# A change to a kernel

A Trainium2 kernel in raw Bass. Each change is traced through the code before it is run; then its result is given, and at the end why.

## The inputs

From the reference program:

~~~python
D_MODEL = 1024
BATCH = 1
SEQ = 512
DEPTH = 2
MIX_W = 768
XATT_HEADS = 4
XATT_DH = 64
XATT_W = XATT_HEADS * XATT_DH
MEM_LEN = 256
CONV_K = 3
ML_HEADS = 6
ML_DH = MIX_W // ML_HEADS
CHUNK = 128
D_IN_CONV = 3 * MIX_W + XATT_W
D_IN_MLSTM = 4 * MIX_W + 2 * ML_HEADS + XATT_W
N_CONV = (DEPTH + 1) // 2
N_MLSTM = DEPTH // 2
N_EXPERTS = 32
N_GROUPS = 8
EXPERTS_PER_GROUP = N_EXPERTS // N_GROUPS
TOP_K = 2
D_FF = 512
MOE_BLOCK = 128
ALPHA = (2.0 * DEPTH) ** 0.25
BETA = (8.0 * DEPTH) ** -0.25
LN_EPS = 1e-5
kernel_name = "hybrid_conv_mlstm_xattn_moe_deepnorm"
_drawn_inputs = setup_inputs
def setup_inputs(seed: int = 0) -> dict:
    key = jax.random.key(seed)
    ks = jax.random.split(key, 20)
    f32 = jnp.float32
    nrm = lambda k, s, sc: jax.random.normal(k, s, f32) * sc
    gate_i = nrm(ks[5], (N_MLSTM, ML_HEADS), 0.1)
    gate_f = jax.random.uniform(ks[6], (N_MLSTM, ML_HEADS), f32, 3.0, 6.0)
    return {
        "x": nrm(ks[0], (BATCH, SEQ, D_MODEL), 1.0),
        "mem": nrm(ks[1], (BATCH, MEM_LEN, D_MODEL), 1.0),
        "conv_w_in": nrm(ks[2], (N_CONV, D_MODEL, D_IN_CONV), D_MODEL ** -0.5),
        "conv_w": nrm(ks[3], (N_CONV, CONV_K, MIX_W), CONV_K ** -0.5),
        "mlstm_w_in": nrm(ks[4], (N_MLSTM, D_MODEL, D_IN_MLSTM), D_MODEL ** -0.5),
        "mlstm_gate_b": jnp.concatenate([gate_i, gate_f], axis=-1),
        "mlstm_norm_g": 1.0 + nrm(ks[7], (N_MLSTM, MIX_W), 0.02),
        "w_kv_mem": nrm(ks[8], (DEPTH, D_MODEL, 2 * XATT_W), D_MODEL ** -0.5),
        "w_out": nrm(ks[9], (DEPTH, MIX_W + XATT_W, D_MODEL), (MIX_W + XATT_W) ** -0.5 * BETA),
        "ln1_g": 1.0 + nrm(ks[10], (DEPTH, D_MODEL), 0.02),
        "ln1_b": nrm(ks[11], (DEPTH, D_MODEL), 0.02),
        "ln2_g": 1.0 + nrm(ks[12], (DEPTH, D_MODEL), 0.02),
        "ln2_b": nrm(ks[13], (DEPTH, D_MODEL), 0.02),
        "router_w": nrm(ks[14], (D_MODEL, N_EXPERTS), D_MODEL ** -0.5),
        "router_b": nrm(ks[15], (N_EXPERTS,), 0.01),
        "w_gate": nrm(ks[16], (DEPTH, N_EXPERTS, D_MODEL, D_FF), D_MODEL ** -0.5),
        "w_up": nrm(ks[17], (DEPTH, N_EXPERTS, D_MODEL, D_FF), D_MODEL ** -0.5),
        "w_down": nrm(ks[18], (DEPTH, N_EXPERTS, D_FF, D_MODEL), D_FF ** -0.5 * BETA),
    }
def setup_inputs(seed=0):
    import zlib
    import numpy as np
    out = dict(_drawn_inputs(seed))
    spreads = {}
    factors = {'mlstm_norm_g': 3.743}
    for name, (base, spread) in spreads.items():
        noise = np.random.default_rng([zlib.crc32(name.encode()), seed]).standard_normal(out[name].shape)
        drawn = base * np.exp(spread * noise) if base else spread * noise
        out[name] = __import__('jax').numpy.asarray(drawn.astype(out[name].dtype))
    for name, factor in factors.items():
        out[name] = (out[name] * factor).astype(out[name].dtype)
    return out
~~~

## The kernel

This version passes the check below. Parts that the changes do not touch are left out, as marked.

~~~python
import concourse.bass as bass
from concourse import mybir
from contextlib import ExitStack
F32 = mybir.dt.float32
F32R = mybir.dt.float32r
BF16 = mybir.dt.bfloat16
I32 = mybir.dt.int32
U32 = mybir.dt.uint32
ALU = mybir.AluOpType
ACT = mybir.ActivationFunctionType
AX = mybir.AxisListType
P = 128
D_MODEL = 1024
# ... lines 14 to 24 left out
N_EXPERTS = 32
N_GROUPS = 8
PER_GROUP = N_EXPERTS // N_GROUPS
# ... lines 28 to 30 left out
TT = SEQ // P
# ... lines 32 to 39 left out
for _e in range(1, N_EXPERTS):
    STREAM += [("gu", _e, 0), ("gu", _e, 1), ("dn", _e - 1, 0)]
STREAM += [("dn", N_EXPERTS - 1, 0)]
# ... lines 43 to 54 left out
    def then(self, ins):
        ins.then_inc(self.sem, 1)
        self.n += 1
        self.eng.wait_ge(self.sem, self.n)
def build_trunk(nc, x, xT_in, memT_in, conv_slabs, conv_qm, mlstm_w_in, smalls, w_kv_mem, w_out,
                ln1_g, ln1_b, ln2_g, ln2_b, w_pack, out):
    ctx = ExitStack()
    with ctx:
# ... lines 63 to 82 left out
        before = sb("before", [P, P], BF16)
        ones_bf = sb("ones_bf", [P, P], BF16)
        ones_f = sb("ones_f", [P, P])
        ahead = sb("ahead", [P, PER_GROUP, PER_GROUP])
        zero_bf = sb("zero_bf", [P, 1], BF16)
        row_of_block = sb("row_of_block", [P, BLK])
        down_from_32 = sb("down_from_32", [P, N_EXPERTS])
# ... lines 90 to 104 left out
        slot_code = sb("slot_code", [P, TT, 2 + PER_GROUP], BF16)
        pos1 = sb("pos1", [P, TT, N_EXPERTS])
        pos_or_none = sb("pos_or_none", [P, TT, N_EXPERTS])
        tok_of_slot = sb("tok_of_slot", [P, N_GROUPS], U32)
        slot_pos, slot_gate = sb("slot_pos", [P, N_GROUPS, PER_GROUP]), sb("slot_gate", [P, N_GROUPS, PER_GROUP])
        gate_of_expert = sb("gate_of_expert", [P, TT, N_EXPERTS])
        most_rows = sb("most_rows", [1, 1], I32)
        bank = [ctx.enter_context(nc.psum_tensor(f"bank{i}", [P, 512], F32)) for i in range(8)]
# ... lines 113 to 120 left out
        const_ready = sem("const_ready")
# ... lines 122 to 157 left out
        class Attention:
# ... lines 159 to 167 left out
            def pe(self, pe, step, p):
                rows = [slice(64 * j, 64 * j + 64) for j in range(2)]
                if step == "S":
                    if p:
                        pe.wait_ge(self.copied, 4 * p)
                    for t in range(TT):
                        for j in range(2):
                            last = nc.tensor.matmul(self.scores(j, t), self.qmT[rows[j], p, t * P:(t + 1) * P],
                                                    self.kT[rows[j], p, :], start=True, stop=True)
                    last.then_inc(self.scored, 1)
                elif step == "T":
# ... lines 179 to 185 left out
                else:
# ... lines 187 to 189 left out
                    for m in range(MT):
                        for j in range(2):
                            h = 2 * p + j
                            last = nc.tensor.matmul(bank[5][rows[j], :], self.v[:, m, 64 * h:64 * h + 64],
                                                    self.probsT[:, 2 * j + m, :], start=(m == 0), stop=(m == MT - 1))
                    last.then_inc(self.valued, 1)
            def dve(self, dve, step, p):
                if step == "S":
# ... lines 198 to 200 left out
                    for j in range(2):
                        for b in range(2):
                            last = nc.vector.tensor_reduce(self.top[:, 4 * j + 2 * b:4 * j + 2 * b + 2],
                                                           self.banks[j][b][:, :].rearrange("p (t m) -> p t m", t=2),
                                                           AX.X, ALU.max)
# ... lines 206 to 214 left out
                elif step == "T":
# ... lines 216 to 247 left out
        def conv_blocks(ph, pad, onehot, ln_rows):
# ... lines 249 to 276 left out
            script += [("S", 0)] + conv(2) + [("T", 0)] + conv(3)[0:1] + [("V", 0), ("S", 1)] + conv(3)[1:]
            script += conv(4) + [("T", 1)] + conv(5) + [("V", 1)]
# ... lines 279 to 282 left out
            split_script = [("W0", 0), ("X", 0), ("W0", 1)] + [("X", k) for k in range(1, KT)] + [("W", 1)]
# ... lines 284 to 311 left out
                a = sum(z[0] in on_act for z in upto)
                if units[n][0] in on_act:
                    eng.wait_ge(by_act, a)
                else:
                    eng.wait_ge(by_dve, n + 1 - a)
# ... lines 317 to 327 stand in the diff
                then(nc.gpsimd.memset(before[:, :], 1.0))
                then(nc.gpsimd.affine_select(out=before[:, :], in_=before[:, :], compare_op=ALU.is_ge,
                                             fill=0.0, base=-1, pattern=[[1, P]], channel_multiplier=-1))
                iota_f = lambda o, pat, base, cm: then(nc.gpsimd.iota(
                    o, pattern=pat, base=base, channel_multiplier=cm, allow_small_or_imprecise_dtypes=True))
                iota_f(row_of_block[:, :], [[1, BLK]], 0, 0)
                iota_f(down_from_32[:, :], [[-1, N_EXPERTS]], N_EXPERTS, 0)
# ... lines 335 to 345 left out
                then(nc.gpsimd.affine_select(out=ahead[:, :, :], in_=ahead[:, :, :], compare_op=ALU.is_ge,
                                             fill=-1e-37, base=0, pattern=[[-1, PER_GROUP], [1, PER_GROUP]],
# ... lines 348 to 350 left out
                nc.gpsimd.memset(half_of_row[64:128, :], 1.0).then_inc(const_ready, 1)
# ... lines 352 to 378 left out
            def conv_pe(pe):
                pe.wait_ge(const_ready, 1)
                for _ in range(50):
                    nc.tensor.matmul(bank[7][:, 0:P], ones_bf[:, :], ones_bf[:, :], start=True, stop=True)
                n = 0
                for st in script:
                    kind = st[0]
# ... lines 386 to 391 stand in the diff
                            evacuated(pe, n - UB)
                        o = bank[2 + n % UB]
                        if st == ("km", 0, 0):
                            pe.wait_ge(kv_lo, 2)
                        if st == ("vm", 0, 0):
# ... lines 397 to 420 left out
            def conv_act(act):
                n = 0
                for st in split_script:
# ... lines 424 to 438 left out
                    elif kind == "X":
# ... lines 440 to 448 left out
                    elif kind in ("S", "T", "V"):
# ... lines 450 to 466 left out
            def conv_dve(dve):
# ... lines 468 to 470 left out
                dve.wait_ge(const_ready, 1)
                for st in split_script:
# ... lines 473 to 489 left out
                    elif kind == "X":
# ... lines 491 to 499 left out
                    elif kind in ("S", "T", "V"):
                        att.dve(dve, kind, st[1])
                    elif kind in ("xin", "bg"):
# ... lines 503 to 507 left out
                        if kind == "xin":
# ... lines 509 to 513 left out
                            for j in (1, 2):
                                then(nc.vector.scalar_tensor_tensor(cb, ub[:, j:SEQ + j], conv_taps[:, j, f:f + 1],
                                                                    cb, ALU.mult, ALU.add))
# ... lines 517 to 538 left out
        def route_memory(l, at):
            names = (("score", TT, N_EXPERTS), ("both", TT, N_EXPERTS), ("total", TT, 1),
                     ("local", TT, PER_GROUP), ("rest", TT, PER_GROUP))
            mem_l = {n: sb(f"{n}_{l}", [P, *dims], at=at) for n, *dims in names}
            mem_l["onehot"] = sb(f"onehot_{l}", [P, TT, N_GROUPS, SLOTS], BF16, at=at)
            mem_l["taken"] = sb(f"taken_{l}", [P, TT, N_EXPERTS + N_GROUPS], BF16, at=at)
            mem_l["gate_parts"] = sb(f"gate_parts_{l}", [P, TT, 3, PER_GROUP], BF16, at=at)
            return mem_l
        def gates_of_picks(mem_l, ready):
# ... lines 548 to 550 left out
            then(V.tensor_tensor(both[:, :, :], score[:, :, :], taken[:, :, 0:N_EXPERTS], ALU.mult))
            then(V.tensor_reduce(total[:, :, :], both[:, :, :], AX.X, ALU.add))
            then(V.reciprocal(total[:, :, :], total[:, :, :]))
            then(V.tensor_tensor(gate_of_expert[:, :, :], both[:, :, :], total[:, :, :].broadcast_to([P, TT, N_EXPERTS]), ALU.mult))
            then(V.tensor_reduce(local[:, :, :], gate_of_expert[:, :, :].rearrange("p t (g j) -> p t j g", j=PER_GROUP),
                                 AX.X, ALU.add))
# ... lines 557 to 560 left out
        def out_blocks(l, ph, mem_l, pad, ln_rows, conv, xgT0, ln2_rows, xturned, xcopied, stored, indexed):
# ... lines 562 to 564 left out
            ln_g, ln_b = ln_rows[:, 0:D_MODEL], ln_rows[:, D_MODEL:2 * D_MODEL]
            gw, shares, logit = own("gw", 2, KT, N_EXPERTS), own("shares", 2, N_EXPERTS), own("logit", N_EXPERTS)
            sel, rank, best = own("sel", N_EXPERTS), own("rank", N_EXPERTS), own("best", N_EXPERTS)
            lead = own("lead", N_GROUPS, PER_GROUP, PER_GROUP)
            spare = own("spare", 1)
            gsum, gfirst, top = own("gsum", N_GROUPS), own("gfirst", N_GROUPS), own("top", 2)
            slot1, idx_f, most = own("slot1", TT, N_GROUPS), own("idx_f", N_GROUPS), own("most", 3)
# ... lines 572 to 576 left out
            in_ln, a_done, b_done, half_summed, summed = s("in_ln"), s("a"), s("b"), s("half_summed"), s("summed")
# ... lines 578 to 581 left out
            CODES, PICKED, POS_AT = 2 + PER_GROUP, N_EXPERTS + N_GROUPS, 256
# ... lines 583 to 585 left out
            logits_of = lambda t: bank[t % 2][:, 0:N_EXPERTS]
            pos_of = lambda t: bank[t % 2][:, POS_AT:POS_AT + PICKED]
            totals = CODE_BANK[:, POS_AT:POS_AT + PICKED]
            def out_sp(sp):
                if conv:
                    conv["taps_done"](sp)
                for row, dst in ((ln1_g, ln_g), (ln1_b, ln_b)):
                    sp.dma_start(dst[:, :], row[l].unsqueeze(0).broadcast_to([P, D_MODEL])).then_inc(in_ln, 16)
# ... lines 594 to 612 left out
            def out_pe(pe):
                first_ks = range(KT if conv else 6)
                def project(o, n, t, k, first=False):
                    (w_hi, w_lo), (h_hi, h_lo) = ((a[:, k, :] for a in w_half[n]), (a[:, k, t * P:(t + 1) * P] for a in h_half))
                    for i, (a, b) in enumerate(((h_hi, w_hi), (h_lo, w_hi), (h_hi, w_lo))):
                        if first and i == 0:
                            continue
# ... lines 620 to 669 left out
                def count(t):
                    pe.wait_ge(chosen, t + 1)
                    for q in range(t + 1):
                        last = nc.tensor.matmul(pos_of(t), before[:, :] if q == t else ones_bf[:, :],
                                                taken[:, q, :], start=(q == 0), stop=(q == t))
                    last.then_inc(counted, 1)
                def keep_busy(n):
                    pe.wait_ge(summed, 2)
                    for _ in range(n):
                        nc.tensor.matmul(bank[5][:, :], ones_bf[:, :], zero_bf[:, :].broadcast_to([P, 512]), start=True, stop=True)
                def clear_first(h):
# ... lines 681 to 684 left out
                    nc.tensor.matmul(FIRST_BANK[h][:, :], ones_bf[:, :], zero_bf[:, :].broadcast_to([P, 512]), start=True, stop=False)
# ... lines 686 to 697 left out
                else:
                    for _ in range(6):
                        nc.tensor.matmul(bank[7][:, :], ones_bf[:, :], zero_bf[:, :].broadcast_to([P, 512]), start=True, stop=True)
# ... lines 701 to 756 left out
            def code_rows(pe):
                for t in range(TT):
                    pe.wait_ge(marked, t + 1)
                    for g in range(N_GROUPS):
# ... lines 761 to 763 left out
                for q in range(TT):
                    last = nc.tensor.matmul(totals, ones_bf[:, :], taken[:, q, :], start=(q == 0), stop=(q == TT - 1))
                last.then_inc(coded, 1)
            def out_act(act):
# ... lines 768 to 800 left out
                for h in range(2):
# ... lines 802 to 804 left out
                    nc.scalar.copy(xgT0[:, 4 * h:4 * h + 4, :],
                                   FIRST_BANK[h][:, :].rearrange("p (c r) -> p c r", c=4)).then_inc(xcopied, 1)
# ... lines 807 to 809 left out
            def out_dve(dve):
                then = dve_chain.then
                V = nc.vector
                def residual(o, t, n, done):
                    half = x_sb[:, t, n * 512:(n + 1) * 512]
                    V.scalar_tensor_tensor(half, half, ALPHA, o[:, :], ALU.mult, ALU.add).then_inc(done, 1)
# ... lines 816 to 822 left out
                def shift(t):
# ... lines 824 to 826 left out
                    V.scalar_tensor_tensor(xt, xt, m[:, 0:1], ln_g[:, :], ALU.subtract, ALU.mult)
                    dve.wait_ge(std_ready, t + 1)
                    V.reciprocal(m[:, 2:3], m[:, 3:4]).then_inc(inv_ready, 1)
                def scale(t):
                    xt = x_sb[:, t, :]
                    dve.wait_ge(inv_ready, t + 1)
                    V.scalar_tensor_tensor(xt, xt, mv[:, t, 2:3], ln_b[:, :], ALU.mult, ALU.add).then_inc(normed, 1)
                def scale_logits(t):
# ... lines 835 to 838 left out
                    V.scalar_tensor_tensor(logit[:, :], logits_of(t), mv[:, t, 2:3],
                                           shares[:, 1, :], ALU.mult, ALU.add).then_inc(scaled_logit, 1)
                def choose(t):
                    in_groups = lambda a: a.rearrange("p (g j) -> p g j", j=PER_GROUP)
                    dve.wait_ge(scored, t + 1)
                    then(V.tensor_tensor(sel[:, :], score[:, t, :], router_bias, ALU.add))
                    m = in_groups(sel[:, :])
                    then(V.tensor_tensor(lead[:, :, :, :], m.unsqueeze(2).broadcast_to([P, N_GROUPS, PER_GROUP, PER_GROUP]),
                                         m.unsqueeze(3).broadcast_to([P, N_GROUPS, PER_GROUP, PER_GROUP]), ALU.subtract))
                    then(V.tensor_tensor(lead[:, :, :, :], lead[:, :, :, :],
                                         ahead[:, :, :].unsqueeze(1).broadcast_to([P, N_GROUPS, PER_GROUP, PER_GROUP]), ALU.is_gt))
                    then(V.tensor_reduce(in_groups(rank[:, :]), lead[:, :, :, :], AX.X, ALU.add))
                    then(V.scalar_tensor_tensor(best[:, :], rank[:, :], 1.5, sel[:, :], ALU.is_lt, ALU.mult))
                    then(V.tensor_reduce(gsum[:, :], in_groups(best[:, :]), AX.X, ALU.add))
                    then(V.tensor_reduce(top[:, 0:1], gsum[:, :], AX.X, ALU.max))
                    then(V.scalar_tensor_tensor(gfirst[:, :], gsum[:, :], top[:, 0:1], down_from_32[:, 0:N_GROUPS],
                                                ALU.is_equal, ALU.mult))
                    then(V.tensor_reduce(top[:, 1:2], gfirst[:, :], AX.X, ALU.max))
                    then(V.tensor_scalar(gsum[:, :], down_from_32[:, 0:N_GROUPS], top[:, 1:2], None, ALU.is_equal))
                    V.tensor_copy(taken[:, t, N_EXPERTS:PICKED], gsum[:, :])
                    V.scalar_tensor_tensor(in_groups(taken[:, t, 0:N_EXPERTS]), in_groups(rank[:, :]), 1.5,
                                           gsum[:, :].unsqueeze(2).broadcast_to([P, N_GROUPS, PER_GROUP]),
                                           ALU.is_lt, ALU.mult).then_inc(chosen, 1)
                def place(t):
# ... lines 863 to 865 left out
                    then(V.scalar_tensor_tensor(pos1[:, t, :], pos[:, 0:N_EXPERTS], 1.0, taken[:, t, 0:N_EXPERTS], ALU.add, ALU.mult))
                    V.scalar_tensor_tensor(slot1[:, t, :], pos[:, N_EXPERTS:PICKED], 1.0, taken[:, t, N_EXPERTS:PICKED], ALU.add, ALU.mult)
# ... lines 868 to 879 left out
                for m in range(2):
                    last = V.tensor_tensor(gw[:, m, :, :], router_sb, ln1_cols[:, m, l, :].unsqueeze(2).broadcast_to([P, KT, N_EXPERTS]),
# ... lines 882 to 889 left out
                then(V.tensor_reduce(shares[:, :, :], GW_BANK[:, :].rearrange("p (m k e) -> p m e k", m=2, k=KT), AX.X, ALU.add))
                V.scalar_tensor_tensor(gw[:, 0, :, :], shares[:, 0, :].unsqueeze(1).broadcast_to([P, KT, N_EXPERTS]), -1.0 / D_MODEL,
                                       gw[:, 0, :, :], ALU.mult, ALU.add).then_inc(gw_ready, 1)
# ... lines 893 to 895 left out
                dve.wait_ge(in_ln, 32)
# ... lines 897 to 909 left out
                for t in range(TT):
                    V.tensor_reduce(slot_code[:, t, 2:CODES], pos1[:, t, :].rearrange("p (g j) -> p j g", j=PER_GROUP), AX.X, ALU.max)
                    V.tensor_tensor(onehot[:, t, :, :], slot1[:, t, :].unsqueeze(2).broadcast_to([P, N_GROUPS, SLOTS]),
                                    row1_of_slot[:, :].unsqueeze(1).broadcast_to([P, N_GROUPS, SLOTS]),
                                    ALU.is_equal).then_inc(marked, 1)
                dve.wait_ge(coded, 1)
                codes = CODE_BANK[:, 0:N_GROUPS * TT * CODES].rearrange("p (g t c) -> p g t c", t=TT, c=CODES)
                then(V.tensor_reduce(idx_f[:, :], codes[:, :, :, 0:2], AX.XY, ALU.add))
                V.tensor_scalar(tok_of_slot[:, :], idx_f[:, :], -1.0, float(SEQ), ALU.mult, ALU.add).then_inc(indexed, 1)
                then(V.tensor_reduce(slot_pos[:, :, :], codes[:, :, :, 2:CODES].rearrange("p g t c -> p g c t"), AX.X, ALU.add))
                V.tensor_reduce(most[:, 0:1], totals[:, 0:N_EXPERTS], AX.X, ALU.max)
                then(V.tensor_reduce(most[:, 1:2], totals[:, N_EXPERTS:PICKED], AX.X, ALU.max))
                then(V.scalar_tensor_tensor(most[:, 2:3], most[:, 1:2], float(BLK - SLOTS), most[:, 0:1], ALU.add, ALU.max))
# ... lines 923 to 937 left out
        def expert_phase(l, mem_l):
# ... lines 939 to 941 left out
            with ph:
# ... lines 943 to 947 left out
                pick = [x_sb[:, 3, 512 + 256 * i:768 + 256 * i].rearrange("p (j r) -> p j r", j=PER_GROUP) for i in range(2)]
                pad = sb(f"pad_{l}", [P, 2560], at=ph)
                ln_rows = sb(f"ln1_rows_{l}", [P, 2 * D_MODEL], at=ph)
                ln_g, ln_b = ln_rows[:, 0:D_MODEL], ln_rows[:, D_MODEL:2 * D_MODEL]
# ... lines 952 to 961 left out
                picked, xturned, xcopied, gu_done, activated, hid_done = (
                    s("p2_" + n) for n in ("picked", "xturned", "xcopied", "gu_done", "activated", "hid_done"))
                hturned, hcopied, y_done, y_copied = (s("p2_" + n) for n in ("hturned", "hcopied", "y_done", "y_copied"))
                gates_split, gates_coded, gates_read, gated_ready, gturned, gcopied = (
                    s("p2_" + n) for n in ("gates_split", "gates_coded", "gates_read", "gated", "gturned", "gcopied"))
                combined, acc_read, var_ready, std_ready, normed, in_ln = (
                    s("p2_" + n) for n in ("combined", "acc_read", "var", "std", "normed", "in_ln"))
# ... lines 969 to 972 left out
                ln_spread = s("p2_ln_spread")
# ... lines 974 to 976 left out
                X_BANK, H_BANK, GU_BANK, Y_BANK, ACC = bank[0], bank[1], bank[2:4], bank[4:6], bank[6:8]
# ... lines 978 to 980 left out
                LAST = N_EXPERTS - 1
# ... lines 982 to 986 left out
                later_sp, later_pool, later_pe, later_act, later_dve = later_blocks(
                    l, ph, x1_rows, to_rows, ln_g, ln_b, scattered, acc_read)
                out_sp, out_pe, code_rows, out_act, out_dve = out_blocks(
                    l, ph, mem_l, pad, ln_rows, conv, xgT[0], (ln_g, ln_b), xturned, xcopied, stored, indexed)
                with nc.Block() as block:
                    @block.sync
                    def _(sp):
# ... lines 994 to 1004 left out
                        for row, dst in ((ln2_g, ln_g), (ln2_b, ln_b)):
                            sp.dma_start(dst[0:1, :], row[l].unsqueeze(0)).then_inc(in_ln, 16)
# ... lines 1007 to 1020 left out
                        if not last_layer:
# ... lines 1022 to 1024 left out
                            sp.wait_ge(gu_done, 2 * N_EXPERTS)
# ... lines 1026 to 1031 left out
                        for i in range(3):
                            sp.wait_ge(scattered[i], 16 * len(range(i, N_GROUPS, 3)))
# ... lines 1034 to 1039 left out
                    def _(pool):
                        def gather(g):
                            if g >= 3:
                                pool.wait_ge(scattered[g % 3], 16 * (g // 3))
                            nc.gpsimd.indirect_dma_start(xg[g % 3], None, x1_rows,
                                                         bass.IndirectOffsetOnAxis(ap=tok_of_slot[:, g:g + 1], axis=0),
                                                         bounds_check=SEQ - 1, oob_is_err=False
# ... lines 1047 to 1060 stand in the diff
                                                         bass.IndirectOffsetOnAxis(ap=tok_of_slot[:, g:g + 1], axis=0),
                                                         xg[g % 3], None, bounds_check=SEQ - 1, oob_is_err=False
                                                         ).then_inc(scattered[g % 3], 16)
                            if g + 3 < N_GROUPS:
                                gather(g + 3)
                        later_pool(pool)
                    @block.tensor
                    def _(pe):
                        def turn_rows(k):
                            q, h = k // 2, k % 2
                            g = q // 2
                            if k == 2 or k % 4 == 0:
                                pe.wait_ge(gathered[g % 3], 16 * (g // 3 + 1))
                                pe.wait_ge(picked, g + 1)
                            pe.wait_ge(xcopied, k)
                            o = X_BANK
                            for c in range(4):
                                last = nc.tensor.matmul(o[:, c * P:(c + 1) * P], xg[g % 3][:, 512 * h + c * P:512 * h + (c + 1) * P],
                                                        pick[g % 2][:, 2 * (q % 2):2 * (q % 2) + 2, :].rearrange("p j r -> p (j r)"),
                                                        start=True, stop=True)
                            last.then_inc(xturned, 1)
                        def gate_up(e, halves=(0, 1)):
# ... lines 1083 to 1089 stand in the diff
                                    for f in range(2):
                                        last = nc.tensor.matmul(GU_BANK[e % 2][64 * f:64 * f + 64, :],
                                                                xgT[e // 2 % 2][:, 4 * h + c, 64 * (e % 2):64 * (e % 2) + 64],
                                                                gu[:, c, f, :], start=(h == 0 and c == 0), stop=(h == 1 and c == 3))
                                    if c == 1 and 2 * e + h < HALVED:
# ... lines 1095 to 1098 left out
                        def turn_hidden(e):
                            pe.wait_ge(hid_done, e + 1)
                            if e:
                                pe.wait_ge(hcopied, e)
                            if e >= 2:
                                pe.wait_ge(gcopied, e // 2)
                            for c in range(2):
                                last = nc.tensor.transpose(H_BANK[:, c * P:(c + 1) * P], hid[e % 2][:, c * P:(c + 1) * P], ident[:, :])
                            last.then_inc(hturned, 1)
                        def turn_gates(q):
                            pe.wait_ge(gated_ready, q + 1)
                            pe.wait_ge(hcopied, 2 * q + 1)
                            if q:
                                pe.wait_ge(gcopied, q)
                            for j in range(2):
                                last = nc.tensor.transpose(H_BANK[:, (2 + j) * P:(3 + j) * P],
                                                           gated[q % 2][:, j, :, :].rearrange("p h r -> p (h r)"), ident[:, :])
                            last.then_inc(gturned, 1)
                        def down(e, halves=(0, 1)):
                            if halves == (1,):
                                pe.wait_ge(last_dn[e - LAST + 1], 16)
                            else:
                                unit_landed(pe, l, "dn", e)
                                pe.wait_ge(hcopied, e + 1)
                                if e >= 2:
                                    pe.wait_ge(y_copied, e - 1)
                            dn = down_view(place_of("dn", e)[0])
                            for f in halves:
                                for c in range(2):
                                    for n in range(2):
                                        last = nc.tensor.matmul(Y_BANK[e % 2][64 * n:64 * n + 64, :], hidT[e % 2][:, c, 64 * f:64 * f + 64],
                                                                dn[:, f, c, 512 * n:512 * n + 512],
                                                                start=(f == 0 and c == 0), stop=(f == 1 and c == 1))
                            if 1 in halves:
                                last.then_inc(y_done, 1)
                        def combine(e):
                            g, j = e // PER_GROUP, e % PER_GROUP
                            pe.wait_ge(y_copied, e + 1)
                            pe.wait_ge(gcopied, e // 2 + 1)
                            if e == 0:
                                pe.wait_ge(gates_read, 1)
                            elif j == 0:
                                pe.wait_ge(acc_read, g)
                            for n in range(2):
                                rows = slice(64 * n, 64 * n + 64)
                                last = nc.tensor.matmul(ACC[n][:, :], gateT[e // 2 % 2][rows, e % 2, :], y[e % 2][rows, :],
                                                        start=(j == 0), stop=(j == PER_GROUP - 1))
                            last.then_inc(combined, 1)
                        def code_gates():
                            pe.wait_ge(xcopied, 2)
                            pe.wait_ge(gates_split, 1)
                            for g in range(N_GROUPS):
                                for t in range(TT):
                                    at = (g * TT + t) * 3 * PER_GROUP
                                    last = nc.tensor.matmul(ACC[0][:, at:at + 3 * PER_GROUP], onehot[:, t, g, :],
                                                            parts[:, t, :, :].rearrange("p q j -> p (q j)"), start=True, stop=True)
                            last.then_inc(gates_coded, 1)
                        if l == 0:
                            conv_pe(pe)
                            pe.wait_ge(const_ready, 2)
                        out_pe(pe)
                        for e in range(LAST - 1):
                            gate_up(e)
# ... lines 1162 to 1175 stand in the diff
                        gate_up(LAST - 1)
                        combine(LAST - 3)
                        down(LAST - 2)
                        turn_hidden(LAST - 1)
                        gate_up(LAST, halves=(0,))
                        combine(LAST - 2)
                        turn_gates(LAST // 2)
                        gate_up(LAST, halves=(1,))
                        down(LAST - 1, halves=(0,))
                        down(LAST - 1, halves=(1,))
                        turn_hidden(LAST)
                        down(LAST, halves=(0,))
                        down(LAST, halves=(1,))
                        combine(LAST - 1)
                        combine(LAST)
                        later_pe(pe)
                        if not last_layer:
                            def turn_back(t):
                                pe.wait_ge(back[t], 16)
                                if t == 0:
                                    pe.wait_ge(acc_read, N_GROUPS)
# ... lines 1197 to 1219 left out
                            for _ in range(40):
                                nc.tensor.matmul(turn_bank(0, 0)[:, 0:P], ones_bf[:, :], ones_bf[:, :], start=True, stop=True)
                    @block.scalar
                    def _(act):
# ... lines 1224 to 1237 left out
                        if l == 0:
                            conv_act(act)
                            act.wait_ge(const_ready, 2)
                        out_act(act)
                        for e in range(N_EXPERTS):
# ... lines 1243 to 1245 left out
                            if e % PER_GROUP == 1 and e > PER_GROUP:
                                std(e // PER_GROUP - 1)
                        put_out(LAST)
                        std(N_GROUPS - 1)
                        later_act(act)
                        if not last_layer:
                            for i in range(4):
                                act.wait_ge(kv_done, i + 1)
                                nc.scalar.copy((kmT if i < 2 else vm)[:, i % 2, :], bank[2 + i][:, 0:256]).then_inc(kv_copied, 1)
                                if i < W1_EARLY:
                                    act.wait_ge(in_w[0], 16)
                                    act.wait_ge(gu_done, 2 * N_EXPERTS)
# ... lines 1258 to 1265 left out
                    def _(dve):
# ... lines 1267 to 1269 left out
                        def mark_rows(g):
                            if g == 0:
                                dve.wait_ge(stored, 16 * TT)
                                dve.wait_ge(xturned, 2)
                            if g >= 2:
                                dve.wait_ge(xturned, 4 * (g - 1))
                            V.tensor_tensor(pick[g % 2], slot_pos[:, g, :].unsqueeze(2).broadcast_to([P, PER_GROUP, BLK]),
                                            row1_of_block[:, :].unsqueeze(1).broadcast_to([P, PER_GROUP, BLK]),
                                            ALU.is_equal).then_inc(picked, 1)
                        def mark_gates(q):
                            g, h = q // 2, slice(2 * (q % 2), 2 * (q % 2) + 2)
                            dve.wait_ge(picked, g + 1)
                            if q >= 2:
                                dve.wait_ge(gturned, q - 1)
                            V.tensor_tensor(gated[q % 2][:, :, :, :], pick[g % 2][:, h, :].unsqueeze(2).broadcast_to([P, 2, 2, BLK]),
                                            slot_gate[:, g, h].unsqueeze(2).unsqueeze(3).broadcast_to([P, 2, 2, BLK]),
                                            ALU.mult).then_inc(gated_ready, 1)
                        def copy_gates(q):
                            dve.wait_ge(gturned, q + 1)
                            dve.wait_ge(hturned, 2 * q + 2)
                            if q >= 2:
                                dve.wait_ge(combined, 2 * q - 2)
                            V.tensor_copy(gateT[q % 2], H_BANK[:, 2 * P:4 * P].rearrange("p (j r) -> p j r", j=2)).then_inc(gcopied, 1)
                        def rows_in(k):
                            q, h = k // 2, k % 2
                            dve.wait_ge(xturned, k + 1)
                            if q >= 2:
                                dve.wait_ge(gu_done, 4 * q - 4)
                            o = X_BANK
                            V.tensor_copy(xgT[q % 2][:, 4 * h:4 * h + 4, :], o[:, :].rearrange("p (c r) -> p c r", c=4)).then_inc(xcopied, 1)
                        def hidden(e):
                            dve.wait_ge(activated, e + 1)
                            V.tensor_tensor(hid[e % 2][:, :], hid[e % 2][:, :], GU_BANK[e % 2][:, 256:512], ALU.mult).then_inc(hid_done, 1)
                        def hidden_in(e):
                            dve.wait_ge(hturned, e + 1)
                            if e >= 2:
                                dve.wait_ge(y_done, e - 1)
                            V.tensor_copy(hidT[e % 2][:, :, :].rearrange("p c r -> p (c r)"), H_BANK[:, 0:256]).then_inc(hcopied, 1)
                        def finish(g):
                            x, m = xg[g % 3], mv[:, g % TT, :]
                            dve.wait_ge(combined, PER_GROUP * (g + 1))
                            for n in range(2):
                                half = x[:, 512 * n:512 * n + 512]
                                last = V.scalar_tensor_tensor(half, half, ALPHA, ACC[n][:, :], ALU.mult, ALU.add)
# ... lines 1314 to 1319 left out
                            if g == 0:
                                dve.wait_ge(ln_spread, 2)
                            then(V.scalar_tensor_tensor(x, x, m[:, 0:1], ln_g, ALU.subtract, ALU.mult))
                            dve.wait_ge(std_ready, g + 1)
                            then(V.reciprocal(m[:, 2:3], m[:, 3:4]))
                            V.scalar_tensor_tensor(x, x, m[:, 2:3], ln_b, ALU.mult, ALU.add).then_inc(normed, 1)
                        if l == 0:
                            conv_dve(dve)
                            dve.wait_ge(const_ready, 2)
# ... lines 1329 to 1344 stand in the diff
                                mark_gates(e // 2)
# ... lines 1346 to 1353 stand in the diff
                        later_dve(dve)
                        if not last_layer:
                            for j in range(3):
                                V.memset(by_k(w1_half[0][0])[:, :, 32 * j + ML_HEADS:32 * j + 32].bitcast(F32), 0.0)
                            for i in range(W1_EARLY):
# ... lines 1359 to 1369 left out
        def later_blocks(l, ph, x1_rows, to_rows, ln_g, ln_b, scattered, acc_read):
# ... lines 1371 to 1383 left out
            gated_ready, xturned, xcopied, gu_done, activated, hid_done = (
                s(n) for n in ("gated", "xturned", "xcopied", "gu_done", "activated", "hid_done"))
# ... lines 1386 to 1391 left out
            def turns(eng, step, begin=None, before=None, after=None):
                top = eng.value_load(most_rows[0:1, 0:1], min_val=0, max_val=SEQ)
                with eng.If(top > BLK):
                    if before:
                        before()
                    with eng.Fori(0, SEQ // BLK) as b:
                        with eng.If(top > b * BLK):
                            if begin:
                                begin(b)
                            with eng.Fori(0, N_EXPERTS) as e:
                                step(e, b * N_EXPERTS + e, b)
# ... lines 1403 to 1410 left out
            def later_sp(sp):
                def before():
                    for i in range(3):
                        sp.wait_ge(scattered[i], 16 * len(range(i, N_GROUPS, 3)))
# ... lines 1415 to 1426 left out
            def later_pool(pool):
                def step(e, n, b):
                    pool.wait_ge(xturned, n + 1)
                    pool.wait_ge(code_read, n + 1)
                    nc.gpsimd.tensor_tensor(rows_idx, idx, no_rows, ALU.add).then_inc(indexed, 1)
# ... lines 1432 to 1435 left out
            def later_pe(pe):
                def before():
                    pe.wait_ge(acc_read, N_GROUPS)
                    for free in (y_done, xturned, combined):
                        pe.sem_inc(free, 1)
                def step(e, n, b):
# ... lines 1442 to 1457 left out
                    pe.wait_ge(xcopied, n + 1)
# ... lines 1459 to 1497 left out
            def later_dve(dve):
                V = nc.vector
                def before():
                    dve.sem_inc(added, 1)
                    V.memset(no_rows, 0)
                    V.tensor_scalar(later_rows, row_of_block[:, :], -float(BLK), None, ALU.add)
                    V.tensor_scalar(pos_or_none[:, :, :], pos1[:, :, :], -1.0, None, ALU.add).then_inc(scaled, 1)
                    dve.wait_ge(scaled, 1)
                    dve.wait_ge(again, 16 * TT)
                def begin(b):
                    V.tensor_scalar(later_rows, later_rows, float(BLK), None, ALU.add).then_inc(moved, 1)
                def step(e, n, b):
# ... lines 1510 to 1520 left out
                    V.tensor_reduce(code[0:64, :], bank[0][0:64, 0:2], AX.X, ALU.add)
                    V.tensor_reduce(code[64:128, :], bank[1][64:128, 0:2], AX.X, ALU.add).then_inc(code_summed, 1)
                    dve.wait_ge(code_summed, n + 1)
                    V.tensor_tensor(idx, code, half_of_row[:, :], ALU.add).then_inc(code_read, 1)
# ... lines 1525 to 1527 left out
                    V.tensor_copy(xgT.rearrange("p c r -> p (c r)"), bank[1][:, :]).then_inc(xcopied, 1)
# ... lines 1529 to 1534 left out
                    for t in range(TT):
                        dve.wait_ge(combined, 4 * n + t + 2)
                        for m in range(2):
                            part = x_sb[:, t, 512 * m:512 * m + 512]
                            last = V.tensor_tensor(part, part, bank[6 + m][:, :], ALU.add)
                        last.then_inc(added, 1)
                    dve.wait_ge(added, 4 * n + 5)
                def after():
                    for t in range(TT):
# ... lines 1544 to 1551 left out
                        V.scalar_tensor_tensor(x, x, m[:, 0:1], ln_g, ALU.subtract, ALU.mult).then_inc(scaled, 1)
# ... lines 1553 to 1556 left out
                        V.scalar_tensor_tensor(x, x, m[:, 2:3], ln_b, ALU.mult, ALU.add).then_inc(normed, 1)
                turns(dve, step, begin, before, after)
            return later_sp, later_pool, later_pe, later_act, later_dve
        def mlstm_phase():
# ... lines 1561 to 1563 left out
            with ph:
# ... lines 1565 to 1608 left out
                script += [("q", h) for h in range(6)] + [("T", 0), ("k", 0), ("V", 0), ("S", 1)]
                script += [("k", h) for h in range(1, 5)] + [("T", 1), ("k", 5), ("V", 1)]
                script += [("wide", 0), ("wide", 1), ("cols", 0)]
                script += [("wide", i) for i in range(2, 8)]
                pieces = [st for st in script if st[0] not in ("S", "T", "V", "cols")]
# ... lines 1614 to 1663 left out
                with nc.Block() as block:
# ... lines 1665 to 1690 left out
                    def _(pe):
                        x_hi, x_lo = x2_half
                        i = m = 0
                        for kind, n in script:
                            if kind in ("S", "T", "V"):
# ... lines 1696 to 1698 left out
                                continue
                            if kind == "cols":
# ... lines 1701 to 1709 left out
                                continue
                            if i >= W1_EARLY:
                                pe.wait_ge(w_lo_ready, i + 1 - W1_EARLY)
                            if kind != "wide":
# ... lines 1714 to 1716 left out
                                for k in range(KT):
                                    if kind == "gates":
# ... lines 1719 to 1722 left out
                                        continue
# ... lines 1724 to 1753 left out
                    def _(act):
# ... lines 1755 to 1785 left out
                        for st in split_script:
                            kind = st[0]
                            if kind in ("S", "T", "V"):
# ... lines 1789 to 1800 left out
                            elif kind in ("cols", "R"):
                                continue
# ... lines 1803 to 1815 left out
                    def _(dve):
# ... lines 1817 to 1820 left out
                        for st in split_script:
                            kind = st[0]
                            if kind in ("S", "T", "V"):
# ... lines 1824 to 1848 left out
                            elif kind == "gates":
# ... lines 1850 to 1853 left out
                                V.tensor_scalar(in_gate, o[0:ML_HEADS, :], gate_bias[0:ML_HEADS, :], None, ALU.add)
                                then(V.tensor_scalar(log_f, o[32:32 + ML_HEADS, :], gate_bias[32:32 + ML_HEADS, :], None, ALU.add))
                                V.tensor_tensor(in_gate, in_gate, o[64:64 + ML_HEADS, :], ALU.add)
                                ins = V.tensor_tensor(log_f, log_f, o[96:96 + ML_HEADS, :], ALU.add)
# ... lines 1858 to 1864 left out
                                for c in range(N_CHUNKS):
                                    z = slice(c * P, (c + 1) * P)
                                    then(V.tensor_tensor_scan(b_row[:, z], t_row[:, z], log_f[:, z], 0.0, ALU.mult, ALU.add))
                                then(V.tensor_tensor(in_gate, in_gate, b_row, ALU.subtract))
                                for c in range(N_CHUNKS):
# ... lines 1870 to 1873 left out
                                    if c < N_CHUNKS - 1:
                                        then(V.tensor_tensor(total_row[:, c + 1:c + 2], top_row[:, at_last], b_row[:, at_last],
                                                             ALU.add))
# ... lines 1877 to 1879 left out
                                V.tensor_tensor(b_row, b_row, top_row, ALU.add).then_inc(m_ready, 1)
# ... lines 1881 to 1892 left out
        def cell_phase(ph, locals_of):
# ... lines 1894 to 1914 left out
            with nc.Block() as block:
# ... lines 1916 to 2062 left out
                def _(dve):
# ... lines 2064 to 2085 left out
                    def sums(c):
                        dve.wait_ge(intra, c + 1)
                        for i in range(2):
                            if c:
                                dve.wait_ge(inter_read, 2 * c - 1 + i)
                                last = V.tensor_tensor(three(qC, i), pair(4, HD)[i], three(qC, i), ALU.add)
# ... lines 2092 to 2095 left out
                    def next_state(c):
                        dve.wait_ge(updated, c + 1)
                        for h in range(ML_HEADS):
                            new = pair(2, HD)[h // 3][:, h % 3, :]
                            if c:
                                last = V.scalar_tensor_tensor(state[:, h, :], state[:, h, :], decay[:, h, c:c + 1], new,
                                                              ALU.mult, ALU.add)
# ... lines 2103 to 2188 left out
def kernel(**inputs):
# ... lines 2190 to 2197 left out
    laid['xT'] = by_partition(given['x'][0].T).reshape(P, KT * SEQ)
    laid['memT'] = by_partition(given['mem'][0].T).reshape(P, KT * MEM_LEN)
# ... lines 2200 to 2213 left out
    small[:, 306:312] = given['mlstm_norm_g'][0].reshape(ML_HEADS, P).T
# ... lines 2215 to 2238 left out
~~~

## The check

Each version is built for the chip and then run in the instruction-level simulator with its race detector on. The run must end, and the outputs must be finite and agree with the reference within bounds. A version can fail by a data race, a semaphore race, a deadlock, NaN or inf, wrong values, a read of memory that it has not written, or a refusal by the build. The simulator fills memory that was never written with NaN and refuses most reads of bytes that still belong to an earlier tile.

## Change 1, to the kernel above

~~~diff
--- before.py
+++ after.py
@@ -317,11 +317,11 @@
             def conv_pool(pool):
                 pool_chain.bind(pool)
                 then = pool_chain.then
+                then(nc.gpsimd.memset(u[:, :, 0:2], 0.0))
+                nc.gpsimd.memset(ones_bf[:, :], 1.0).then_inc(const_ready, 1)
                 then(nc.gpsimd.memset(ident[:, :], 0.0))
                 then(nc.gpsimd.affine_select(out=ident[:, :], in_=ident[:, :], compare_op=ALU.not_equal,
                                              fill=1.0, base=0, pattern=[[-1, P]], channel_multiplier=1))
-                then(nc.gpsimd.memset(u[:, :, 0:2], 0.0))
-                nc.gpsimd.memset(ones_bf[:, :], 1.0).then_inc(const_ready, 1)
                 then(nc.gpsimd.memset(future_big[:, :], 0.0))
                 then(nc.gpsimd.affine_select(out=future_big[:, :], in_=future_big[:, :], compare_op=ALU.is_ge,
                                              fill=BIG, base=0, pattern=[[1, P]], channel_multiplier=-1))
@@ -386,6 +386,8 @@
                     if kind in ("S", "T", "V"):
                         if st == ("S", 0):
                             evacuated(pe, units.index(("qm", 1)))
+                        if st == ("T", 0):
+                            pe.wait_ge(const_ready, 2)
                         att.pe(pe, kind, st[1])
                     else:
                         if n >= UB:
@@ -1047,14 +1049,14 @@
                                                          ).then_inc(gathered[g % 3], 16)
                         if l == 0:
                             conv_pool(pool)
-                        pool.wait_ge(in_ln, 32)
-                        for rows in (ln_g, ln_b):
-                            nc.gpsimd.partition_broadcast(rows[:, :], rows[0:1, :]).then_inc(ln_spread, 1)
                         pool.wait_ge(indexed, 1)
                         pool.wait_ge(stored, 16 * TT)
                         pool.wait_ge(xturned, 2)
                         for g in range(3):
                             gather(g)
+                        pool.wait_ge(in_ln, 32)
+                        for rows in (ln_g, ln_b):
+                            nc.gpsimd.partition_broadcast(rows[:, :], rows[0:1, :]).then_inc(ln_spread, 1)
                         for g in range(N_GROUPS):
                             pool.wait_ge(normed, g + 1)
                             nc.gpsimd.indirect_dma_start(to_rows,
@@ -1083,7 +1085,7 @@
                             if e >= 2:
                                 pe.wait_ge(hid_done, e - 1)
                             for h in halves:
-                                pe.wait_ge(xcopied, h + 1 if e == 0 else 2 * (e // 2) + 2)
+                                pe.wait_ge(xcopied, 2 * (e // 2) + h + 1)
                                 unit_landed(pe, l, "gu", e, h)
                                 gu = gate_up_view(place_of("gu", e, h)[0])
                                 for c in range(4):
@@ -1162,14 +1164,17 @@
                             if e == 0:
                                 continue
                             if e == 1:
+                                turn_hidden(0)
                                 code_gates()
-                                turn_hidden(0)
                                 down(0)
                                 turn_rows(2)
+                                turn_hidden(1)
+                                turn_gates(0)
+                                turn_rows(3)
+                                continue
                             turn_rows(e + 2)
-                            if e >= 2:
-                                combine(e - 2)
-                                down(e - 1)
+                            combine(e - 2)
+                            down(e - 1)
                             if e % 2:
                                 turn_gates(e // 2)
                             turn_hidden(e)
@@ -1329,16 +1334,24 @@
                         out_dve(dve)
                         mark_rows(0)
                         gates_of_picks(mem_l, gates_split)
-                        for e in range(N_EXPERTS):
+                        hidden(0)
+                        hidden_in(0)
+                        dve.wait_ge(gates_coded, 1)
+                        V.tensor_reduce(slot_gate[:, :, :], ACC[0][:, 0:N_GROUPS * TT * 3 * PER_GROUP].rearrange(
+                            "p (g t j) -> p g j t", t=3 * TT, j=PER_GROUP), AX.X, ALU.add).then_inc(gates_read, 1)
+                        dve.wait_ge(gates_read, 1)
+                        hidden(1)
+                        mark_gates(0)
+                        mark_rows(1)
+                        rows_in(2)
+                        hidden_in(1)
+                        copy_gates(0)
+                        rows_in(3)
+                        for e in range(2, N_EXPERTS):
                             g, j = e // PER_GROUP, e % PER_GROUP
-                            if e and e + 2 < N_EXPERTS:
+                            if e + 2 < N_EXPERTS:
                                 rows_in(e + 2)
                             hidden(e)
-                            if e == 0:
-                                dve.wait_ge(gates_coded, 1)
-                                V.tensor_reduce(slot_gate[:, :, :], ACC[0][:, 0:N_GROUPS * TT * 3 * PER_GROUP].rearrange(
-                                    "p (g t j) -> p g j t", t=3 * TT, j=PER_GROUP), AX.X, ALU.add).then_inc(gates_read, 1)
-                                dve.wait_ge(gates_read, 1)
                             if j == 1 and g:
                                 finish(g - 1)
                             if e % 2 == 0:
@@ -1346,8 +1359,6 @@
                             if j == 0 and g + 1 < N_GROUPS:
                                 mark_rows(g + 1)
                             hidden_in(e)
-                            if e == 0:
-                                rows_in(2)
                             if e % 2:
                                 copy_gates(e // 2)
                         finish(N_GROUPS - 1)
~~~

### Trace

1. Hunks in order.
- `conv_pool`: the memsets of `u` and `ones_bf` (first `const_ready` increment) move ahead of the two `ident` instructions.
- `conv_pe`: a new `pe.wait_ge(const_ready, 2)` before `("T", 0)`.
- Pool stream: the `in_ln` wait and the two `partition_broadcast` calls move behind `gather(0..2)`.
- `gate_up`: the wait becomes `xcopied >= 2 * (e // 2) + h + 1`.
- PE loop, e = 1: the order becomes `turn_hidden(0)`, `code_gates()`, `down(0)`, `turn_rows(2)`, `turn_hidden(1)`, `turn_gates(0)`, `turn_rows(3)`, then `continue`. Banks 0, 1, 4 and 6.
- DVE loop: experts 0 and 1 are unrolled in a new order, and the loop starts at e = 2.

2. Constants. Is `ident` read before it is written? It is now complete only some time after `const_ready` 1. The second increment, on `half_of_row[64:128, :]`, follows the `then` waits on both `ident` instructions, so value 2 covers it. PE waits for 2 before step T, whose transposes sit in omitted lines. `ones_bf`, used by the 50 warm-up matmuls, is covered by value 1, and so is `u[:, :, 0:2]`, since `then` waits for that memset first. The printed part of `conv_pool` up to the second increment holds only constants, so the new wait makes no visible cycle.

3. Pool order. `gather` still waits `indexed >= 1`, `stored >= 16 * TT` and `xturned >= 2`; none of these needs `ln_spread`. Pool reaches the broadcasts before its first `normed` wait, so `finish(0)` can proceed. The SP waits before the ln2 row loads and the place of `xg` are in omitted lines; nothing printed makes the gathers depend on `in_ln`.

4. `gate_up` wait. Rows k = 2q + h fill half h of `xgT[q % 2]`, and that copy brings `xcopied` to k + 1. e = 0 and 1 wait 1, 2; e = 2 and 3 wait 3, 4; e = 31 waits 31, 32. Half h is the only half that the body reads, through `4 * h + c`. Overwriting is still guarded by `gu_done >= 4 * q - 4`. The new count is exact.

5. PE and DVE, start. `gate_up(0)` and `gate_up(1)` need `xcopied` 1 and 2, from the ACT copies. DVE runs `mark_rows(0)`, `gates_of_picks`, `hidden(0)` (`hid_done` 1) and `hidden_in(0)` (needs `hturned` 1). PE's `turn_hidden(0)` needs only `hid_done` 1. Does it overwrite bank 1 while something older reads it? The printed DVE uses of the earlier bank contents stand before `hidden(0)` in the DVE's strict FIFO, and `gate_up(0)` already waited for both ACT copies. `code_gates` then needs `gates_split` 1, and DVE takes `gates_coded` afterwards. `down(0)` needs `hcopied` 1, already given. No cycle so far.

6. Middle of the prologue. `turn_rows(2)` needs `gathered[0]` 16, `picked` 1 and `xcopied` 2, and gives `xturned` 3. `turn_hidden(1)` needs `hid_done` 2 and `hcopied` 1, which DVE supplies through `hidden(1)`, provided ACT's omitted lines activate expert 1 without waiting for later work. `turn_gates(0)` needs `gated_ready` 1 from `mark_gates(0)` and `hcopied` 1. `rows_in(2)` gives `xcopied` 3 for `turn_rows(3)`. `copy_gates(0)` needs `gturned` 1 and `hturned` 2. All these increments lie earlier on the other queue, so this does not deadlock.

7. Bank 1 order. The two transposers share one bank: `turn_hidden` writes `H_BANK[:, 0:256]` and `turn_gates` writes `H_BANK[:, 256:512]`, with `H_BANK = bank[1]`. The order in the loop body is still `turn_gates(e // 2)` and then `turn_hidden(e)` for odd e. There, `hidden_in(e)` waits `hturned >= e + 1`, a count given after both writes. In the new e = 1 branch the order is reversed: `turn_hidden(1)` brings `hturned` to 2, and `turn_gates(0)` comes after it.
   Which accesses to bank 1 can now be in flight together? DVE's `hidden_in(1)` waits only `dve.wait_ge(hturned, 2)` (its `y_done` wait starts at e = 2), then reads columns 0:256 on all 128 partitions. PE's `turn_gates(0)` writes columns 256:512 on all 128 partitions.

8. Is there an edge from `turn_gates(0)` to `hidden_in(1)`? The direct one would be `gturned`, but DVE first waits for `gturned` in `copy_gates(0)`, one step after `hidden_in(1)`. `rows_in(2)`, just before, waits `xturned` 3, from a matmul issued earlier than `turn_hidden(1)`.
   Is there an edge the other way? `turn_gates(0)` waits `hcopied >= 2 * q + 1` = 1, which `hidden_in(0)` supplied; `hidden_in(1)` gives 2. Its `gated_ready` 1 comes from `mark_gates(0)`, before `hidden_in(1)`. So neither direction is ordered.

9. Do disjoint columns close it? No. The Trainium skill's PSUM page counts a TensorE write and a VectorE read in the same bank and 32-partition quadrant as a collision even at disjoint columns, and asks for semaphore guards by bank. The surrounding waits follow that rule: `copy_gates` waits `hturned >= 2 * q + 2`, and `turn_hidden` waits `gcopied >= e // 2`.
   On timing, DVE still has `mark_rows(1)` and `rows_in(2)` to run after `mark_gates(0)`, which may let the two transposes finish first. No semaphore makes that certain.

10. Remaining places. At e = 2, `turn_rows(4)` needs `picked` 2 and `xcopied` 4, both from the DVE prologue. `combine(0)` needs `gcopied` 1 and `gates_read` 1. `turn_hidden(2)` needs `hcopied` 2 and `gcopied` 1. At e = 3 the order is `turn_gates(1)`, `turn_hidden(3)`, as in step 7's loop body. In the tail, `turn_gates(15)` needs `hcopied` 31 and `turn_hidden(31)` follows it, so the bank stays ordered. The removed e = 0 and e = 1 work (`rows_in(2)`, `rows_in(3)`, `mark_rows(1)`, `mark_gates(0)`, `copy_gates(0)`) all stands in the prologue. Values are otherwise unchanged.

11. Weighing. No deadlock, stale read or miscount appears in the printed lines. One fault stands: bank 1 is written by `turn_gates(0)` and read by `hidden_in(1)` with no order between them. A detector that works from semaphore order should report it; one that looks only at actual overlap might not. The forecast is a data race on a PSUM bank.

Verdict before the run: it fails with a data race (chance of passing: 27 in 100).

### Result

The version failed with a data race.

~~~text
PsumBankConflict: PSUM bank conflict (core 0): DVE READ(bank1) and the earlier PE WRITE(bank1) both use PSUM bank 1, partitions 0-31, and nothing orders them: the earlier instruction is PE instruction #1109 and engine DVE is only synchronized with PE instructions through #1107.
Prior Instruction I-1849 :  PE Matmult out=[dt.float32@bank1_set+384:[[512, 128], [1, 128]]] in=[dt.float32@ident_set:[[128, 128], [1, 128]], dt.float32@pad_0_set+2176:[[2560, 128], [1, 128]]] start_tensor_calc=True stop_tensor_calc=True is_transpose=True tile_size=(128, 128) tile_position=(0, 0)  update:S[p2_gturned_0]++1
Current Instruction I-4615 : DVE TensorCopy wait:S[p2_hturned_0]>=2 out=[dt.float32@pad_0_set+1792:[[2560, 128], [1, 256]]] in=[dt.float32@bank1_set:[[512, 128], [1, 256]]]  update:S[p2_hcopied_0]++1
~~~

## Trying a fix

Steps 7 and 8 found it: PE #1109 is the second transpose of `turn_gates(0)`, `bank1` +384, and `hidden_in(1)` waits only `p2_hturned_0` 2, given at #1107. A repair must put both transposes before that increment; restoring the loop body's order does.

~~~diff
--- before.py
+++ after.py
@@ -1169,6 +1169,6 @@
                                 down(0)
                                 turn_rows(2)
+                                turn_gates(0)
                                 turn_hidden(1)
-                                turn_gates(0)
                                 turn_rows(3)
                                 continue
~~~

`hturned` 2 now follows both writes, so `hidden_in(1)` and `copy_gates(0)` are covered. `turn_gates(0)` still waits `hcopied` 1, behind the read in `hidden_in(0)`. Its `gated_ready` 1 needs `hidden(1)` and `mark_gates(0)`, neither of which needs `turn_hidden(1)`, so no cycle arises. No count changes. The remaining risk is a later fault the first hid, such as the moved broadcasts against left-out users of their memory; nothing printed shows one. Chance of passing: 88 in 100.

The patched version passed the check.

The run confirms that bank 1 is ordered and that no hidden fault stopped the check; the patched version was not run on a chip. The patch cures the fault. It gives up issuing `turn_hidden(1)` ahead of `turn_gates(0)`, so that transpose now also waits behind `gated_ready` 1. A `gturned` wait before `hidden_in(1)` on DVE would also order the pair, so the try's "must" was too strong: the two transposes need not come before the `hturned` increment, as long as the read is ordered with them. No other hunk was tested alone.

## Why change 1 failed

The rule comes from the Trainium skill's PSUM page: two engines on one PSUM bank and 32-partition quadrant must be ordered by a semaphore, even at disjoint columns. In the passing kernel the loop body ran `turn_gates(e // 2)` before `turn_hidden(e)`, and PE matmuls complete in program order, so the `hturned` count covered both writes.

A chip is exposed too: the same page says an overlap raises `PSUM_COLLISION` and colliding reads mostly return wrong data. Whether the two overlap in time here was not run; DVE's `rows_in(2)` may delay the read past the write.

The trace in hindsight. Steps 7 and 8 decided it, and both hold. The result settles the doubt in step 11 over whether the detector goes by order or by actual overlap: it says "nothing orders them". Steps 2, 3, 5 and 6 rested partly on left-out lines: the step T transposes, the SP waits before the ln2 rows, the waits before the ACT copies, and the activations. Apart from its one swap, the patched version keeps those moves and passes.

To carry over. When two producers on PE that share a PSUM bank are swapped, check that each reader on another engine is still ordered with every write to that bank, not only with the write to the columns it reads: either the reader waits for a count given after the write, or the write waits for a count given after the read.
